# A change to a kernel

A Trainium2 kernel in Tile for eight cores. Each change is traced through the code before it is run; then its result is given, and at the end why.

## The inputs

From the reference program:

~~~python
D_MODEL = 1024
BATCH = 1
SEQ = 1024
DEPTH = 1
RET_HEADS = 4
RET_DK = 128
RET_DV = 256
RET_CHUNK = 128
GLA_HEADS = 4
GLA_DK = 128
GLA_DV = 256
GLA_RANK = 16
GLA_TAU = 16.0
GLA_LOG_GATE_MIN = -1.0
GLA_CHUNK = 64
SWA_Q_HEADS = 16
SWA_KV_HEADS = 4
SWA_HEAD_DIM = 64
SWA_WINDOW = 128
N_BRANCH = 3
BRANCH_WIDTH = RET_HEADS * RET_DV
D_FF = -(-8 * D_MODEL // (3 * 256)) * 256
NORM_EPS = 1e-6
GN_EPS = 1e-5
IN_SPLITS = (
    RET_HEADS * RET_DK, RET_HEADS * RET_DK, RET_HEADS * RET_DV, RET_HEADS * RET_DV,
    GLA_HEADS * GLA_DK, GLA_HEADS * GLA_DK, GLA_HEADS * GLA_DV, GLA_HEADS * GLA_DV, GLA_RANK,
    SWA_Q_HEADS * SWA_HEAD_DIM, SWA_KV_HEADS * SWA_HEAD_DIM, SWA_KV_HEADS * SWA_HEAD_DIM,
    N_BRANCH * D_MODEL,
)
D_IN = sum(IN_SPLITS)
kernel_name = "hybrid_retnet_gla_swa_gated_block"
_drawn_inputs = setup_float32
def setup_float32(seed: int = 0) -> dict:
    key = jax.random.key(0)
    ks = jax.random.split(key, 17)
    f32 = jnp.float32
    def nrm(k, shape, scale):
        return jax.random.normal(k, shape, f32) * scale
    def gain(k, n):
        return 1.0 + nrm(k, (DEPTH, n), 0.05)
    return {
        'x': nrm(ks[0], (BATCH, SEQ, D_MODEL), 1.0),
        'norm_mix_pre': gain(ks[1], D_MODEL),
        'norm_mix_post': gain(ks[2], D_MODEL),
        'w_in': nrm(ks[3], (DEPTH, D_MODEL, D_IN), D_MODEL ** -0.5),
        'ret_norm_w': gain(ks[4], RET_HEADS * RET_DV),
        'ret_norm_b': nrm(ks[5], (DEPTH, RET_HEADS * RET_DV), 0.02),
        'gla_w_alpha2': nrm(ks[6], (DEPTH, GLA_RANK, GLA_HEADS * GLA_DK), GLA_RANK ** -0.5),
        'gla_b_alpha': nrm(ks[7], (DEPTH, GLA_HEADS * GLA_DK), 0.1),
        'gla_norm_w': gain(ks[8], GLA_HEADS * GLA_DV),
        'attn_sinks': nrm(ks[9], (DEPTH, SWA_Q_HEADS), 0.5),
        'w_branch': nrm(ks[10], (DEPTH, N_BRANCH, BRANCH_WIDTH, D_MODEL), BRANCH_WIDTH ** -0.5),
        'w_out': nrm(ks[11], (DEPTH, D_MODEL, D_MODEL), D_MODEL ** -0.5),
        'norm_ffn_pre': gain(ks[12], D_MODEL),
        'norm_ffn_post': gain(ks[13], D_MODEL),
        'ffn_w_gate': nrm(ks[14], (DEPTH, D_MODEL, D_FF), D_MODEL ** -0.5),
        'ffn_w_up': nrm(ks[15], (DEPTH, D_MODEL, D_FF), D_MODEL ** -0.5),
        'ffn_w_down': nrm(ks[16], (DEPTH, D_FF, D_MODEL), D_FF ** -0.5),
    }
def setup_float32(seed=0):
    import zlib
    import numpy as np
    out = dict(_drawn_inputs(seed))
    spreads = {}
    factors = {'ret_norm_b': 4.897, 'attn_sinks': 3.247}
    for name, (base, spread) in spreads.items():
        noise = np.random.default_rng([zlib.crc32(name.encode()), seed]).standard_normal(out[name].shape)
        drawn = base * np.exp(spread * noise) if base else spread * noise
        out[name] = __import__('jax').numpy.asarray(drawn.astype(out[name].dtype))
    for name, factor in factors.items():
        out[name] = (out[name] * factor).astype(out[name].dtype)
    return out
def setup_inputs():
    return {k: jnp.asarray(v).astype(jnp.bfloat16) for k, v in setup_float32(0).items()}
~~~

## The kernel

This version passes the check below. Parts that the changes do not touch are left out, as marked.

~~~python
import math
import concourse.bass as bass
from concourse import mybir
from concourse.replica_groups import get_cc_xor_peer_info
F32 = mybir.dt.float32
BF16 = mybir.dt.bfloat16
I32 = mybir.dt.int32
U8 = mybir.dt.int8
ACT = mybir.ActivationFunctionType
ALU = mybir.AluOpType
AX = mybir.AxisListType
S = 1024
D = 1024
NT = 8
KD = 8
DFF = 2816
NF = DFF // 128
NEG = -1.0e30
GROUP = [list(range(8))]
C_GQ, C_GA, C_SQ, C_SK, C_GATE = 3072, 6144, 6160, 7184, 7696
KB = 1024
Z1 = 87 * KB
Z2 = 127 * KB
ZT = 177 * KB
TOP = 208 * KB - 160
OFF = {}
def _lay(start, items):
    for name, kb in items:
        OFF[name] = int(start)
        start += kb * KB
    return int(start)
# ... lines 32 to 56 left out
_lay(OFF["y"], [("gaT", 2), ("alpha2", 0.25), ("ga_own", 0.25)])
_e = _lay(Z1, [(f"w{a}{i}", 8 if i < 5 else 4) for i in range(6) for a in "gu"])
assert _e <= ZT
_lay(OFF["wg0"], [("every0", 3.5), ("every1", 3.5), ("every2", 3.5), ("every3", 3.5)])
# ... lines 61 to 65 left out
def input_shard_spec():
    head = ("core_b", "hbm")
    return {
        "x": (None, ("core_a", "core_b", "hbm"), None),
        "ret_norm_w": (None, head),
        "ret_norm_b": (None, head),
        "gla_norm_w": (None, head),
        "gla_w_alpha2": (None, None, head),
        "gla_b_alpha": (None, head),
        "attn_sinks": (None, ("core_a", "core_b", "hbm")),
    }
def kernel(tc, ins, outs):
    nc = tc.nc
    out = outs[0]
    ET = mybir.EngineType
    pid_sp = nc.sync.partition_id()
    pid_dve = nc.vector.partition_id()
    pid_act = nc.scalar.partition_id()
    x = ins["x"][0]
    w_in = ins["w_in"][0].rearrange("(k p) c -> p k c", p=128)
# ... lines 86 to 88 left out
    ):
        small = [SMALL0]
        seen = {}
        def kt(shape, dt, name, bufs=1):
            free = math.prod(shape[1:]) * mybir.dt.size(dt)
            off = OFF.get(name, seen.get(name))
            if off is None:
                off = seen[name] = small[0]
                small[0] += -(-free // 32) * 32 * bufs
                assert small[0] <= SMALL1, (name, small[0])
            return keep.tile(shape, dt, name=name, tag=name, bufs=bufs, offset=off)
        def bank(shape, dt=F32, name="mm", tag="mm", bufs=8):
            return psp.tile(shape, dt, name=name, tag=tag, bufs=bufs)
# ... lines 102 to 118 left out
        def h_tile(k, t):
            return hT[k // 2][:, t, k % 2, :]
        def h_half(k, half):
            return hT[k // 2][:, half * 4 : half * 4 + 4, k % 2, :]
        gaT = kt([32, NT, 128], BF16, "gaT")
        kv_all = kt([128, 8, 512], BF16, "kv_all")
        with (
            tc.manual_schedule(engines={ET.PE, ET.Activation, ET.DVE, ET.Pool, ET.SP}),
            tc.collective(
                replica_groups=GROUP,
                shared_outs=[rcvg[:], rcvs[:], rcvl[:], gaT[:], kv_all[:]] + [piece[:] for piece in hT],
                sems=9,
            ) as cc,
        ):
            xcut = ((0, 640), (640, D))
            xo = [kt([128, hi - lo], BF16, f"xo{h}") for h, (lo, hi) in enumerate(xcut)]
            for h, (lo, hi) in enumerate(xcut):
                nc.scalar.dma_start(out=xo[h][:], in_=x[:, lo:hi])
            def feature_tile(k):
                h = k * 128 // xcut[0][1]
                return xo[h][:, k * 128 - xcut[h][0] : (k + 1) * 128 - xcut[h][0]]
            wpre = kt([KD, 128], BF16, "wpre")
            nc.sync.dma_start(
                out=wpre[:], in_=ins["norm_mix_pre"][0].rearrange("(k p) -> k p", p=128)
            )
            wskv = kt([128, KD, 64], BF16, "wskv")
            wga = kt([128, KD, 32], BF16, "wga")
            nc.gpsimd.memset(wga[:], 0.0)
            kv_off = C_SK + (pid_sp % 2) * 256 + (pid_sp // 2) * 64
            nc.sync.dma_start(out=wskv[:], in_=w_in[:, :, bass.ds(kv_off, 64)])
            nc.sync.dma_start(out=wga[:, :, 0:16], in_=w_in[:, :, C_GA : C_GA + 16])
            wsq = kt([128, KD, 128], BF16, "wsq")
            nc.sync.dma_start(out=wsq[:], in_=w_in[:, :, bass.ds(C_SQ + pid_sp * 128, 128)])
            alpha2 = kt([32, 128], BF16, "alpha2")
            nc.gpsimd.memset(alpha2[:], 0.0)
            nc.sync.dma_start(out=alpha2[0:16, :], in_=ins["gla_w_alpha2"][0])
            balpha = kt([128, 1], BF16, "balpha")
            nc.sync.dma_start(out=balpha[:], in_=ins["gla_b_alpha"].rearrange("o p -> p o"))
            sink = kt([128, 2], BF16, "sink")
            nc.sync.dma_start(out=sink[:], in_=ins["attn_sinks"][0:1, :].to_broadcast([128, 2]))
            base_v = (pid_sp // 4) * 3072 + 1024 + (pid_sp % 4) * 256
            wvg = kt([128, KD, 2, 256], BF16, "wvg")
            def load_vg(k):
                for a in range(2):
                    ld = nc.sync.dma_start(
                        out=wvg[:, k : k + 2, a, :],
                        in_=w_in[:, k : k + 2, bass.ds(base_v + 1024 * a, 256)],
                    )
                    first = ld if a == 0 else first
                return first
            load_vg(0)
            def after(ins, sent):
                tc.add_manual_dep(
                    ins.ins, sent.name,
                    mybir.DependencyInfo(
                        mybir.DependencyClass.Sync, mybir.DependencyReason.DATA
                    ),
                    reason="bulk loads behind the messages",
                )
            ones_f = kt([128, 128], BF16, "setup")
            nc.gpsimd.memset(ones_f[:], 1.0)
            nc.gpsimd.memset(mhalf[:], -0.5)
            nc.gpsimd.affine_select(
                out=ident[:], in_=ones_f[:], pattern=[[-1, 128]],
                compare_op=ALU.is_equal, fill=0.0, base=0, channel_multiplier=1,
            )
            scratch = kt([128, 1], F32, "scratch")
            nc.scalar.activation(scratch[:], ident[:, 0:1], ACT.Sqrt)
            smask = kt([128, NT, 128], BF16, "smask")
            nc.vector.memset(smask[:], 1.0)
            nc.vector.memset(smask[:, :, 0:1], 0.0)
            sv = kt([128, NT, 64], BF16, "sv")
            tab = kt([128, 7, 8], F32, "tab")
            nc.gpsimd.memset(tab[:], 0.0)
            nc.gpsimd.memset(tab[:, 0, 0:4], 1.0)
            nc.gpsimd.memset(tab[:, 1, 4:8], 1.0)
            nc.gpsimd.memset(tab[:, 3, 0:4], 1e-5)
            nc.gpsimd.memset(tab[:, 6, 0:4], 1e30)
            nc.gpsimd.memset(tab[:, 3, 4:8], 1e-6)
            rx = kt([128, 8], F32, "ssx")
            jk = kt([128, xcut[0][1]], BF16, "junka")
            nc.scalar.activation(jk[:], xo[0][:], ACT.Square, accum_out=rx[:, 0:1])
            jk = kt([128, D - xcut[0][1]], BF16, "junkv")
            nc.vector.scalar_tensor_tensor(
                out=jk[:], in0=xo[1][:], scalar=1.0, in1=xo[1][:], op0=ALU.mult, op1=ALU.mult,
                accum_out=rx[:, 1:2],
            )
            nc.gpsimd.tensor_scalar(rx[:, 2:3], rx[:, 0:1], 1.0 / D, 1e-6, ALU.mult, ALU.add)
            nc.scalar.activation(
                rx[:, 3:4], rx[:, 1:2], ACT.Sqrt, scale=1.0 / D, bias=rx[:, 2:3]
            )
            warm = bank([128, 512])
            for _ in range(4):
                nc.tensor.matmul(warm[:], lhsT=ident[:], rhs=smask[:, 0:4, :], start=True, stop=True)
            wpre_f = kt([128, KD], F32, "wpre_f")
            wps = bank([128, KD], BF16)
            nc.tensor.transpose(wps[:], wpre[:], ident[0:KD, 0:KD])
            diag = kt([128, 128], BF16, "diag")
            nc.vector.reciprocal(rx[:, 4:5], rx[:, 3:4])
            nc.vector.tensor_scalar_mul(diag[:], ident[:], rx[:, 4:5])
            nc.scalar.copy(wpre_f[:], wps[:])
            incx, hos = [], []
            for i in range(4):
                ho = kt([128, 2, 128], BF16, f"ho{i}")
                for j in range(2):
                    k = 2 * i + j
                    tp = bank([128, 128])
                    nc.tensor.matmul(
                        tp[:], lhsT=feature_tile(k), rhs=diag[:], start=True, stop=True
                    )
                    if j == 0:
                        nc.vector.tensor_scalar_mul(ho[:, j, :], tp[:], wpre_f[:, k : k + 1])
                    else:
                        nc.scalar.activation(
                            ho[:, j, :], tp[:], ACT.Copy, scale=wpre_f[:, k : k + 1]
                        )
                hos.append(ho)
            def send_h(i):
                incx.append(
                    cc.remote_dma_broadcast_einops(
                        hT[i][:], hos[i][:], remote_sem=cc.sems[3 + i],
                        repeat="R p k t -> S p R k t",
                    )
                )
            send_h(0)
            send_h(1)
            gps = bank([32, 128])
            for k in range(KD):
                nc.tensor.matmul(
                    gps[:], lhsT=wga[:, k, :], rhs=hos[k // 2][:, k % 2, :],
                    start=(k == 0), stop=(k == KD - 1),
                )
            ga_own = kt([32, 128], BF16, "ga_own")
            nc.vector.tensor_copy(ga_own[:], gps[:])
            inca = cc.remote_dma_broadcast_einops(
                gaT[:], ga_own[:], remote_sem=cc.sems[7], repeat="R p t -> S p R t"
            )
            send_h(2)
            sent = nc.cur_bb.bb.instructions[-1]
            send_h(3)
            cc.wait_inc(cc.sems[7], inca, acquire=[gaT[:]])
            for i in range(4):
                cc.wait_inc(cc.sems[3 + i], incx[i], acquire=[hT[i][:]])
            for k in range(2, KD, 2):
                ld = load_vg(k)
                if k == 2:
                    after(ld, sent)
            def proj(lhs_of_k, half, m=128):
                ps = bank([m, 512])
                for k in range(KD):
                    nc.tensor.matmul(
                        ps[:].rearrange("p (a c) -> p a c", a=4), lhsT=lhs_of_k(k),
                        rhs=h_half(k, half), start=(k == 0), stop=(k == KD - 1),
                    )
                return slice(half * 512, (half + 1) * 512), ps
            for h in range(2):
                tp = bank([128, 4, 128], BF16)
                for j in range(4):
                    nc.tensor.transpose(tp[:, j, :], feature_tile(h * 4 + j), ident[:])
                nc.scalar.copy(xoT[:, h * 4 : h * 4 + 4, :], tp[:])
            nc.scalar.activation(scratch[:], ident[:, 0:1], ACT.Exp)
            pid_store = nc.partition_id([ET.SP, ET.Activation])
            nc.gpsimd.memset(ones[:], 1.0 / D)
            for c, n in ((2, 64), (4, 32)):
                fc = fold[c][:, 0:n]
                nc.gpsimd.tensor_add(fc, ident[:, 0:n], ident[:, n : 2 * n])
                for j in range(2, c):
                    nc.gpsimd.tensor_add(fc, fc, ident[:, j * n : j * n + n])
                nc.gpsimd.tensor_scalar_mul(fc, fc, 1.0 / D)
                for j in range(1, c):
                    nc.gpsimd.tensor_copy(fold[c][:, j * n : j * n + n], fc)
            nc.gpsimd.memset(eps4[:], 4e-6)
            nc.gpsimd.memset(eps1[:], 1e-6)
            for h in range(4):
                nc.gpsimd.memset(tab[:, 2, h : h + 1], math.log1p(-(2.0 ** (-5 - h))))
            for q in range(16):
                nc.gpsimd.memset(
                    tab[:, 4 + q % 2, q // 2 : q // 2 + 1], -(2.0 ** (-8.0 * (q + 1) / 16))
                )
            cst = kt([128, 7], F32, "cst")
            nc.vector.tensor_copy(
                cst[:], tab[:, :, bass.ds(pid_dve, 1)].rearrange("p a o -> p (a o)")
            )
            sel_ret, sel_gla, zcap, eps_h = (cst[:, i : i + 1] for i in range(4))
            zoff = kt([128, 1], F32, "zoff")
            nc.gpsimd.tensor_copy(zoff[:], balpha[:])
            nc.gpsimd.tensor_add(zoff[:], zoff[:], cst[:, 6:7])
            nsel_ret = kt([128, 1], F32, "nsel_ret")
            nc.gpsimd.tensor_scalar_mul(nsel_ret[:], sel_ret, -1.0)
            hsel = kt([128, 2], F32, "hsel")
            nc.gpsimd.tensor_scalar_mul(hsel[:], cst[:, 0:2], 0.5)
            dist_i = kt([128, 256], I32, "dist_i")
            nc.gpsimd.iota(dist_i[:], pattern=[[-1, 256]], base=128, channel_multiplier=1)
            dist = kt([128, 256], F32, "dist")
            nc.gpsimd.tensor_copy(dist[:], dist_i[:])
            bias = kt([128, 2, 256], F32, "bias")
            for a in range(2):
                nc.gpsimd.tensor_scalar_mul(bias[:, a, :], dist[:], cst[:, 4 + a : 5 + a])
            nc.gpsimd.affine_select(
                out=bias[:], in_=bias[:], pattern=[[0, 2], [-1, 256]],
                compare_op=ALU.is_ge, fill=NEG, base=128, channel_multiplier=1,
            )
            nc.gpsimd.affine_select(
                out=bias[:], in_=bias[:], pattern=[[0, 2], [1, 256]],
                compare_op=ALU.is_ge, fill=NEG, base=-1, channel_multiplier=-1,
            )
            sink_f = kt([128, 2], F32, "sink_f")
            nc.gpsimd.tensor_copy(sink_f[:], sink[:])
            kps = bank([128, 4, 128])
            qps = [bank([128, 4, 128]) for _ in range(2)]
            skT = kt([128, S], BF16, "skT")
            svT = kt([128, 512], BF16, "svT")
            zm = kt([128, S], F32, "zm")
            def log_decay():
                for half in range(2):
                    ps = bank([128, 512])
                    sl = slice(half * 512, (half + 1) * 512)
                    nc.tensor.matmul(
                        ps[:], lhsT=alpha2[:],
                        rhs=gaT[:, half * 4 : half * 4 + 4, :].rearrange("p a c -> p (a c)"),
                        start=True, stop=True,
                    )
                    nc.vector.tensor_scalar(zm[:, sl], ps[:], zoff[:], -16.0, ALU.add, ALU.max)
                nc.scalar.activation(zm[:], zm[:], ACT.Exp, scale=-1.0)
                nc.scalar.activation(zm[:], zm[:], ACT.Ln, bias=1.0)
            def keys_values(i):
                for k in (2 * i, 2 * i + 1):
                    for half in range(2):
                        nc.tensor.matmul(
                            kps[half * 64 : half * 64 + 64, :, :], lhsT=wskv[:, k, :],
                            rhs=h_half(k, half), start=(k == 0), stop=(k == KD - 1),
                        )
            def queries(i):
                for half in range(2):
                    for k in (2 * i, 2 * i + 1):
                        nc.tensor.matmul(
                            qps[half][:], lhsT=wsq[:, k, :], rhs=h_half(k, half),
                            start=(k == 0), stop=(k == KD - 1),
                        )
            keys_values(0)
            queries(0)
            log_decay()
            queries(1)
            keys_values(1)
            keys_values(2)
            queries(2)
            keys_values(3)
            xkv = kt([128, 512], BF16, "xkv")
            kv_made = nc.vector.tensor_copy(xkv[:], kps[:].rearrange("p a c -> p (a c)"))
            inckv = cc.remote_dma_broadcast_einops(
                kv_all[:], xkv[:], remote_sem=cc.sems[8], repeat="R p t -> S p R t"
            )
            cc.wait_inc(cc.sems[8], inckv, acquire=[kv_all[:]])
            queries(3)
            lnw = kt([128, 3, 256], BF16, "lnw")
            for i, nm in enumerate(("ret_norm_w", "ret_norm_b", "gla_norm_w")):
                ld = nc.sync.dma_start(
                    out=lnw[:, i, :], in_=ins[nm][0:1, :].to_broadcast([128, 256])
                )
                if i == 0:
                    after(ld, kv_made.ins)
            base_sp = (pid_sp // 4) * 3072 + (pid_sp % 4) * 128
            wqk = kt([128, KD, 2, 128], BF16, "wqk")
            for a in (1, 0):
                nc.sync.dma_start(
                    out=wqk[:, :, a, :], in_=w_in[:, :, bass.ds(base_sp + 512 * a, 128)]
                )
            wgt = kt([128, KD, 3, 128], BF16, "wgt")
            nc.sync.dma_start(
                out=wgt[:].rearrange("p k n c -> p k (n c)"),
                in_=w_in[:, :, bass.ds(C_GATE + pid_sp * 384, 384)],
            )
            w_eff = kt([128, 256], BF16, "w_eff")
            b_eff = kt([128, 256], BF16, "b_eff")
            w_tmp = kt([128, 256], F32, "w_tmp")
            nc.gpsimd.tensor_scalar_mul(w_tmp[:], lnw[:, 0, :], hsel[:, 0:1])
            nc.gpsimd.tensor_scalar_mul(b_eff[:], lnw[:, 1, :], hsel[:, 0:1])
            cmask = kt([128, 4, 128], U8, "cmask")
            ones_u = kt([128, 4, 128], U8, "ones_u")
            nc.gpsimd.memset(ones_u[:], 1)
            nc.gpsimd.affine_select(
                out=cmask[:], in_=ones_u[:], pattern=[[0, 4], [1, 128]],
                compare_op=ALU.is_ge, fill=0.0, base=0, channel_multiplier=-1,
            )
            AT = kt([128, NT, 128], BF16, "AT")
            nc.gpsimd.memset(AT[:], 0.0)
            def load_branch(n):
                wbr[n] = kt([128, KD, D], BF16, f"wbr{n}")
                nc.sync.dma_start(
                    out=wbr[n][:], in_=ins["w_branch"][0, n].rearrange("(k p) d -> p k d", p=128)
                )
            load_branch(2)
            load_branch(0)
            sqT = kt([128, S], BF16, "sqT")
            for half in range(2):
                sl = slice(half * 512, (half + 1) * 512)
                ps = qps[half][:].rearrange("p a c -> p (a c)")
                nc.scalar.mul(sqT[:, sl], ps, 0.125)
            vt = kt([128, NT, 256], BF16, "vt")
            ga_t = kt([128, NT, 256], BF16, "ga_t")
            gb_t = kt([128, NT, 256], BF16, "gb_t")
            def vg_proj(t):
                ps = bank([128, 2, 256])
                for k in range(KD):
                    nc.tensor.matmul(
                        ps[:].rearrange("p a c -> p (a c)"),
                        lhsT=h_tile(k, t),
                        rhs=wvg[:, k, :, :].rearrange("p a c -> p (a c)"),
                        start=(k == 0), stop=(k == KD - 1),
                    )
                return ps
            def vg_out(t, ps):
                nc.scalar.copy(vt[:, t, :], ps[:, 0, :])
                th = kt([128, 256], BF16, "th", bufs=2)
                nc.scalar.activation(th[:], ps[:, 1, :], ACT.Tanh, scale=0.5)
                gs = kt([128, 256], BF16, "gs", bufs=4)
                nc.vector.scalar_tensor_tensor(
                    out=gs[:], in0=th[:], scalar=1.0, in1=ps[:, 1, :],
                    op0=ALU.add, op1=ALU.mult,
                )
                nc.gpsimd.tensor_mul(ga_t[:, t, :], gs[:], w_eff[:])
                nc.gpsimd.tensor_mul(gb_t[:, t, :], gs[:], b_eff[:])
            class Window:
                def __init__(self, g):
                    self.g = g
                def scores(self):
# ... lines 445 to 450 left out
                    for j2 in range(2):
                        pair = [bank([128, 2, 256]) for _ in range(2)]
                        k0s = [0 if g * 4 + j2 * 2 + jj > 0 else 128 for jj in range(2)]
                        for jj, k0 in enumerate(k0s):
                            n = g * 4 + j2 * 2 + jj
# ... lines 456 to 476 left out
                    )
                def exps(self, lo, hi):
                    for i in range(lo, hi):
                        k0 = 0 if self.g * 4 + i // 2 > 0 else 128
                        nc.scalar.activation(
                            self.P[:, i, k0:], self.L[:, i, k0:], ACT.Exp,
                            bias=self.nm[:, i : i + 1], accum_out=self.sm[:, i : i + 1],
                        )
                    if hi == 8:
                        nc.scalar.activation(self.es[:], self.es[:], ACT.Exp)
                def flip(self):
                    g = self.g
                    self.PT = kt([128, 8, 2, 128], BF16, "PT")
                    for j2 in range(2):
                        pt = bank([128, 4, 2, 128], BF16)
                        for i2 in range(4):
                            i = j2 * 4 + i2
                            for kb in range(2):
                                if g * 4 + i // 2 > 0 or kb == 1:
# ... lines 496 to 498 left out
                                    )
                        if g == 0 and j2 == 0:
                            nc.scalar.copy(self.PT[:, 0:2, 1, :], pt[:, 0:2, 1, :])
                            nc.scalar.copy(self.PT[:, 2:4, :, :], pt[:, 2:4, :, :])
                        else:
                            nc.scalar.copy(self.PT[:, j2 * 4 : j2 * 4 + 4, :, :], pt[:])
                def values(self):
                    g = self.g
                    po = bank([128, 8, 64])
                    for i in range(8):
                        n = g * 4 + i // 2
                        for kb in range(0 if n > 0 else 1, 2):
                            nc.tensor.matmul(
                                po[:, i, :], lhsT=self.PT[:, i, kb, :], rhs=sv[:, n - 1 + kb, :],
# ... lines 513 to 520 left out
                def emit(self):
                    pt = bank([128, 4, 128], BF16)
                    for j in range(4):
                        nc.tensor.transpose(
                            pt[:, j, :],
                            self.ob[:, 2 * j : 2 * j + 2, :].rearrange("p a d -> p (a d)"), ident[:],
                        )
                    nc.scalar.copy(msgs[:, self.g * 4 : (self.g + 1) * 4, :], pt[:])
# ... lines 529 to 535 left out
            for half in range(2):
                sl, hs = slice(half * 512, (half + 1) * 512), slice(half * 64, half * 64 + 64)
                for eng, pid, a in ((nc.vector, pid_dve, 0), (nc.scalar, pid_act, 1)):
                    copy = eng.tensor_copy if a == 0 else eng.copy
                    copy(
                        skT[a * 64 : a * 64 + 64, sl],
# ... lines 542 to 587 left out
            def k_proj(half):
                sl, ps = proj(lambda k: wqk[:, k, 1, :], half)
                nc.vector.tensor_mul(kiT[:, sl], ps[:], einv[:, sl])
            def q_proj(half):
                sl, ps = proj(lambda k: wqk[:, k, 0, :], half)
                nc.vector.scalar_tensor_tensor(
                    out=qdT[:, sl], in0=ps[:], scalar=128.0 ** -0.5, in1=edec[:, sl],
                    op0=ALU.mult, op1=ALU.mult,
                )
# ... lines 597 to 612 left out
            def flip_k():
                pst = bank([128, NT, 128], BF16)
                for c in range(NT):
                    nc.tensor.transpose(pst[:, c, :], kiT[:, c * 128 : (c + 1) * 128], ident[:])
                nc.vector.tensor_copy(kit[:], pst[:])
            def intra(g):
                ps = bank([128, 4, 128])
                for j in range(4):
                    sl = slice((g * 4 + j) * 128, (g * 4 + j + 1) * 128)
                    nc.tensor.matmul(
                        ps[:, j, :], lhsT=kiT[:, sl], rhs=qdT[:, sl], start=True, stop=True
                    )
                nc.vector.copy_predicated(AT[:, g * 4 : (g + 1) * 4, :], cmask[:], ps[:])
            def state(c):
# ... lines 627 to 629 left out
                if c == 0:
                    nc.vector.tensor_copy(st[:], ps[:])
                else:
                    nc.vector.scalar_tensor_tensor(
                        out=st[:], in0=lin["st"][:], scalar=fs[:, c - 1 : c], in1=ps[:],
# ... lines 635 to 658 left out
            def head_stats(g):
                cs = slice(2 * g, 2 * g + 2)
                m2 = kt([128, 2], F32, "m2", bufs=2)
                nc.vector.scalar_tensor_tensor(
                    out=m2[:], in0=mv[:, cs, 0], scalar=sel_gla, in1=mv[:, cs, 0],
                    op0=ALU.mult, op1=ALU.mult,
                )
                nc.vector.scalar_tensor_tensor(
                    out=m2[:], in0=m2[:], scalar=eps_h, in1=mv[:, cs, 1],
                    op0=ALU.add, op1=ALU.add,
                )
                nc.gpsimd.tensor_tensor(rs[:, cs], m2[:], mhalf[:, 0:2], ALU.pow)
            def head_scale(g):
# ... lines 672 to 677 left out
                for j in range(2):
# ... lines 679 to 683 left out
                    )
                    lin["y", g].append(y)
            def head_gate(g):
                for j in range(2):
                    c, y = 2 * g + j, lin["y", g][j]
                    nc.vector.tensor_mul(y[:], y[:], ga_t[:, c, :])
                for j in range(2):
                    c, y = 2 * g + j, lin["y", g][j]
                    nc.vector.tensor_add(y[:], y[:], gb_t[:, c, :])
            def head_flip(g):
                tp = bank([128, 2, 2, 128], BF16)
                for j in range(2):
                    for b in range(2):
                        nc.tensor.transpose(
                            tp[:, j, b, :], lin["y", g][j][:, b * 128 : (b + 1) * 128], ident[:]
                        )
                nc.scalar.copy(msgl[:, 2 * g : 2 * g + 2, :, :], tp[:])
            def gates(n, half):
                _, ps = proj(lambda k: wgt[:, k, n, :], half)
                nc.scalar.activation(
                    msgg[:, half * 4 : (half + 1) * 4, n, :],
                    ps[:].rearrange("p (a c) -> p a c", a=4), ACT.Tanh, scale=0.5,
                )
            FG = [(0, 4), (4, 4), (8, 4), (12, 4), (16, 4), (20, 2)]
# ... lines 708 to 711 left out
            def load_ffn(i):
                f0, nf = FG[i]
                for d, v_, a in ((wg, vg, "g"), (wu, vu, "u")):
                    d[i] = kt([128, KD, nf * 128], BF16, f"w{a}{i}")
                    yield nc.sync.dma_start(out=d[i][:], in_=v_[:, :, f0 * 128 : (f0 + nf) * 128])
            def load_down(i):
                f0, nf = FG[i]
                wd[i] = kt([128, nf, D], BF16, f"wd{i}")
                return nc.sync.dma_start(out=wd[i][:], in_=vd[:, f0 : f0 + nf, :])
            wout = kt([128, KD, D], BF16, "wout")
            nc.sync.dma_start(
                out=wout[:], in_=ins["w_out"][0].rearrange("(k p) d -> p k d", p=128)
            )
            load_branch(1)
            for c, wp in wpost.items():
                n, w = 128 // c, D // c
                for j in range(c):
                    nc.sync.dma_start(
                        out=wp[j * n : j * n + n, :],
                        in_=ins["norm_ffn_post"][0:1, j * w : j * w + w].to_broadcast([n, w]),
                    )
            for tl, nm in ((wpostT, "norm_mix_post"), (wpre2T, "norm_ffn_pre")):
                nc.sync.dma_start(out=tl[:], in_=ins[nm][0].rearrange("(k p) -> p k", p=128))
            flip_k()
            w1.flip()
# ... lines 737 to 794 left out
        with tc.manual_schedule(engines={ET.PE, ET.Activation, ET.DVE, ET.Pool}):
            one = ident[:, 0:1]
            scratch = kt([128, 1], F32, "scratch")
            tc.keep_in_program_order(nc.scalar.activation(scratch[:], one, ACT.Sqrt))
            HT = 64
            halves = (slice(0, HT), slice(HT, 128))
            wpost_e = kt([128, KD, HT], BF16, "wpost_e")
            wpre2_e = kt([128, KD, HT], BF16, "wpre2_e")
            for e, w in ((wpost_e, wpostT), (wpre2_e, wpre2T)):
                tc.keep_in_program_order(
                    nc.gpsimd.tensor_copy(e[:], w[:].unsqueeze(2).to_broadcast([128, KD, HT]))
                )
            mT = kt([128, KD, 128], BF16, "mT")
            ms = kt([128, KD, 128], F32, "ms")
            x1T = kt([128, KD, 128], BF16, "x1T")
            h2T = kt([128, KD, 128], BF16, "h2T")
            lo4, hi4, all8 = slice(0, 4), slice(4, 8), slice(0, 8)
            def branch(n, ps, dbs, sl):
                for j, db in enumerate(range(dbs.start, dbs.stop)):
                    for k in range(KD):
                        rhs = rcvs[:, k, sl] if n == 2 else rcvl[:, n * 4 + k // 2, k % 2, sl]
                        nc.tensor.matmul(
                            ps[:, j, :], lhsT=wbr[n][:, k, db * 128 : (db + 1) * 128], rhs=rhs,
                            start=(k == 0), stop=(k == KD - 1),
                        )
            def gated(n, ps, dbs, sl, dst):
                nc.vector.scalar_tensor_tensor(
                    out=dst, in0=rcvg[:, n * 8 + dbs.start : n * 8 + dbs.stop, sl], scalar=1.0,
                    in1=ps, op0=ALU.add, op1=ALU.mult,
                )
            def product(n, row, dbs, adder=nc.gpsimd):
                ps = bank([128, 4, HT])
                branch(n, ps, dbs, row.sl)
                mm2 = kt([128, 4, HT], F32, "mm2", bufs=4)
                at = (slice(None), dbs, row.sl)
                def gate():
                    gated(n, ps[:], dbs, row.sl, mm2[:])
                def add():
                    if n == 0:
                        adder.tensor_add(ms[at], ms[at], mm2[:])
                    else:
                        nc.vector.tensor_add(mT[at], ms[at], mm2[:])
                return gate, add
            class Row:
                def __init__(self, a):
                    self.a, self.sl = a, halves[a]
                def w_out(self):
                    self.y = bank([128, KD, HT])
                    for ks in (range(0, 4), range(4, KD)):
                        for db in range(KD):
                            for k in ks:
                                nc.tensor.matmul(
                                    self.y[:, db, :], lhsT=wout[:, k, db * 128 : (db + 1) * 128],
                                    rhs=mT[:, k, self.sl], start=(k == 0 and db == 0),
                                    stop=(k == KD - 1 and db == KD - 1),
                                )
                def square(self, src):
                    self.sq = kt([128, KD, HT], BF16, "sg", bufs=2)
                    nc.scalar.activation(self.sq[:], src, ACT.Square)
                def mean(self, eps):
                    ps = bank([128, HT])
                    for k in range(KD):
                        nc.tensor.matmul(
                            ps[:], lhsT=ones[:], rhs=self.sq[:, k, :],
                            start=(k == 0), stop=(k == KD - 1),
                        )
                    self.q = kt([128, HT], F32, "rq", bufs=2)
                    nc.scalar.activation(self.q[:], ps[:], ACT.Sqrt, bias=eps[:])
                def rstd(self):
                    self.r = kt([128, HT], BF16, "rb", bufs=2)
                    with nc.allow_low_precision(reason="scales a bf16 row"):
                        nc.vector.reciprocal(self.r[:], self.q[:])
                def normed(self, out, x, n):
                    nc.vector.tensor_mul(
                        out, x, self.r[:].unsqueeze(1).to_broadcast([128, n, HT])
                    )
                def weigh(self):
                    self.square(self.y[:])
                    self.yw = kt([128, KD, HT], BF16, "ywT", bufs=2)
                    nc.vector.tensor_mul(self.yw[:], self.y[:], wpost_e[:])
                def residual(self):
                    x1 = x1T[:, :, self.sl]
                    self.rstd()
                    self.normed(self.yw[:], self.yw[:], KD)
                    nc.vector.tensor_add(x1, self.yw[:], xoT[:, :, self.sl])
                    self.square(x1)
                def weigh2(self):
                    self.x1w = kt([128, KD, HT], BF16, "x1wT", bufs=2)
                    nc.vector.tensor_mul(self.x1w[:], x1T[:, :, self.sl], wpre2_e[:])
                def finish(self):
                    self.rstd()
                    for ks in (lo4, hi4):
                        self.normed(h2T[:, ks, self.sl], self.x1w[:, ks, :], 4)
            for dbs in (lo4, hi4):
                ps = bank([128, 4, 128])
                branch(2, ps, dbs, slice(0, 128))
                gated(2, ps[:], dbs, slice(0, 128), ms[:, dbs, :])
            ra, rb = Row(0), Row(1)
            for n in (0, 1):
                for dbs in (lo4, hi4):
                    for step in product(n, ra, dbs):
                        step()
            ra.w_out()
            ra.weigh()
            for step in product(0, rb, lo4):
                step()
            ra.mean(eps4)
            g0, a0 = product(0, rb, hi4, nc.vector)
            g1, a1 = product(1, rb, lo4)
            ra.residual()
            g0()
            g1()
            a1()
            a0()
            g2, a2 = product(1, rb, hi4)
            g2()
            a2()
            ra.mean(eps1)
            ra.weigh2()
            rb.w_out()
            ra.finish()
            rb.weigh()
            hid = kt([128, NF, 128], BF16, "hid")
            class Group:
                def __init__(self, i, sl=slice(0, 128)):
                    self.i, self.sl, self.n = i, sl, sl.stop - sl.start
                    self.p = {}
                def mm(self, a):
                    w = (wg, wu)[a][self.i]
                    if self.n == 128:
                        self.p[a] = bank([128, 4, 128])
                    else:
                        if a == 0:
                            self.both = bank([128, 2, 4, self.n])
                        self.p[a] = self.both[:, a, :, :]
                    for j in range(FG[self.i][1]):
                        for k in range(KD):
                            nc.tensor.matmul(
                                self.p[a][:, j, :], lhsT=w[:, k, j * 128 : (j + 1) * 128],
                                rhs=h2T[:, k, self.sl], start=(k == 0), stop=(k == KD - 1),
                            )
                def act(self):
                    f0, nf = FG[self.i]
                    sg = kt([128, 4, self.n], BF16, "sg", bufs=2)
                    nc.scalar.activation(sg[:, 0:nf, :], self.p[0][:, 0:nf, :], ACT.Silu)
                    nc.vector.tensor_mul(
                        hid[:, f0 : f0 + nf, self.sl], sg[:, 0:nf, :], self.p[1][:, 0:nf, :]
                    )
            early = [Group(i, ra.sl) for i in (4, 1, 0)]
            early[0].mm(0)
            rb.mean(eps4)
            rb.residual()
            early[0].mm(1)
            early[1].mm(0)
            rb.weigh2()
            early[1].mm(1)
            rb.mean(eps1)
            rb.finish()
            early[2].mm(0)
            early[2].mm(1)
            for g in early:
                g.act()
            for i in (4, 1, 0):
                g = Group(i, rb.sl)
                for a in range(2):
                    g.mm(a)
                g.act()
            for i in (2, 3, 5):
                g = Group(i)
                for a in range(2):
                    g.mm(a)
                g.act()
            tc.keep_in_program_order(nc.scalar.activation(scratch[:], one, ACT.Sqrt))
            class Last:
                def __init__(self, i, t0, n):
                    self.i, self.sl, self.n = i, slice(t0, t0 + n), n
                    self.parts, self.w = 128 // n, D * n // 128
                    self.ps = bank([128, self.w])
                    self.r = kt([128, 2], F32, "n3", bufs=2)
                    self.s = kt([128, 1], BF16, "n3s", bufs=2)
                def residual(self):
                    tp = bank([128, self.w // 128, 128], BF16)
                    for j in range(self.w // 128):
                        for c in range(self.parts):
                            nc.tensor.transpose(
                                tp[c * self.n : c * self.n + self.n, j, :],
                                x1T[:, c * self.w // 128 + j, self.sl], ident[:],
                            )
                    self.x1 = kt([128, self.w], BF16, f"x1f{self.i}")
                    nc.scalar.copy(self.x1[:], tp[:].rearrange("p j c -> p (j c)"))
                def mm(self, fr):
                    for f in fr:
                        for c in range(self.parts):
                            nc.tensor.matmul(
                                self.ps[c * self.n : c * self.n + self.n, :],
                                lhsT=hid[:, f, self.sl],
                                rhs=wd[f // 4][:, f % 4, c * self.w : c * self.w + self.w],
                                start=(f == 0), stop=(f == NF - 1),
                            )
                def square(self):
                    jk = kt([128, self.w], BF16, "sg", bufs=2)
                    with nc.allow_low_precision(reason="partial sums enter a bf16 product"):
                        nc.scalar.activation(
                            jk[:], self.ps[:], ACT.Square, accum_out=self.s[:]
                        )
                    self.yw = kt([128, self.w], F32, f"yw{self.i}")
                    nc.vector.tensor_mul(self.yw[:], self.ps[:], wpost[self.parts][:])
                def finish(self):
                    ms_ = bank([128, 1])
                    nc.tensor.matmul(
                        ms_[:], lhsT=fold[self.parts][:], rhs=self.s[:], start=True, stop=True
                    )
                    nc.scalar.activation(self.r[:, 0:1], ms_[:], ACT.Sqrt, bias=eps1[:])
                    nc.vector.reciprocal(self.r[:, 1:2], self.r[:, 0:1])
                    for lo in range(0, self.w, 256):
                        cs = slice(lo, lo + 256)
                        nc.vector.scalar_tensor_tensor(
                            out=fin[self.i][:, cs], in0=self.yw[:, cs], scalar=self.r[:, 1:2],
                            in1=self.x1[:, cs], op0=ALU.mult, op1=ALU.add,
                        )
            batches = ((0, 64), (64, 32), (96, 32))
            fin = [kt([128, D * n // 128], BF16, f"fin{i}") for i, (_, n) in enumerate(batches)]
            lasts = [Last(i, t0, n) for i, (t0, n) in enumerate(batches)]
            for last in lasts:
                last.residual()
            for i, last in enumerate(lasts):
                f0 = 0
                if i > 0:
                    f0 = 6 if i == 1 else 8
                    last.mm(range(0, f0))
                    lasts[i - 1].finish()
                last.mm(range(f0, NF))
                last.square()
            lasts[-1].finish()
        sends = ((0, 0), (0, 256), (1, 0), (2, 0))
        every = [kt([128, 7, 256], BF16, f"every{h}") for h in range(len(sends))]
        with tc.collective(
            replica_groups=GROUP, shared_outs=[e[:] for e in every], sems=len(sends)
        ) as cc:
            for arm in tc.SwitchCoreId([ET.Pool]):
                rank = arm.logical % 8
                if rank == 0:
                    cc.wait_entry_barrier(synchronizes=[])
                    for h in range(len(sends)):
                        cc.wait_inc(cc.sems[h], 80, acquire=[every[h][:]])
                else:
                    peer = get_cc_xor_peer_info(arm.logical, rank, node_id_4=arm.node_id_4)
                    for h, (i, lo) in enumerate(sends):
                        cc.remote_dma(
                            every[h][:, rank - 1, :], fin[i][:, lo : lo + 256], remote_sem=cc.sems[h],
                            pid=peer.peer_pid, routing_id=peer.peer_routing_id,
                            dma_engine_mask=peer.peer_dma_mask,
                        )
            with tc.If(pid_store == 0):
                for h, (i, lo) in enumerate(sends):
                    t0, n = batches[i]
                    parts = 128 // n
                    rows = out[0].rearrange("(r t) (c d) -> c t r d", r=8, c=parts)[
                        :, t0 : t0 + n, :, :
                    ]
                    final = i == len(batches) - 1
                    if lo == 0:
                        eng = nc.scalar if final else nc.sync
                        eng.dma_start(out=rows[:, :, 0, :], in_=fin[i][:])
                    for c in range(parts):
                        eng = nc.scalar if final and 2 * c >= parts else nc.sync
                        eng.dma_start(
                            out=rows[c, :, 1:8, lo : lo + 256],
                            in_=every[h][c * n : c * n + n, :, :],
                        )
~~~

## The check

Each version is built for the chip and then run in the instruction-level simulator with its race detector on. The run must end, and the outputs must be finite and agree with the reference within bounds. A version can fail by a data race, a semaphore race, a deadlock, NaN or inf, wrong values, a read of memory that it has not written, or a refusal by the build. The simulator fills memory that was never written with NaN and refuses most reads of bytes that still belong to an earlier tile. Tile gives a tile its slot at its first write; tiles of one tag take their slots in the order in which the code first writes them, while other ready work may be reordered; a deadlock over slots is found when the kernel is built.

## Change 1, to the kernel above

~~~diff
--- before.py
+++ after.py
@@ -277,7 +277,6 @@
                     nc.tensor.transpose(tp[:, j, :], feature_tile(h * 4 + j), ident[:])
                 nc.scalar.copy(xoT[:, h * 4 : h * 4 + 4, :], tp[:])
             nc.scalar.activation(scratch[:], ident[:, 0:1], ACT.Exp)
-            pid_store = nc.partition_id([ET.SP, ET.Activation])
             nc.gpsimd.memset(ones[:], 1.0 / D)
             for c, n in ((2, 64), (4, 32)):
                 fc = fold[c][:, 0:n]
@@ -964,6 +963,8 @@
                 for a in range(2):
                     g.mm(a)
                 g.act()
+                if i == 2:
+                    pid_store = nc.partition_id([ET.SP, ET.Activation])
             tc.keep_in_program_order(nc.scalar.activation(scratch[:], one, ACT.Sqrt))
             class Last:
                 def __init__(self, i, t0, n):
@@ -1053,12 +1054,16 @@
                         :, t0 : t0 + n, :, :
                     ]
                     final = i == len(batches) - 1
+                    stores = []
                     if lo == 0:
-                        eng = nc.scalar if final else nc.sync
-                        eng.dma_start(out=rows[:, :, 0, :], in_=fin[i][:])
+                        stores.append(nc.sync.dma_start(out=rows[:, :, 0, :], in_=fin[i][:]))
                     for c in range(parts):
-                        eng = nc.scalar if final and 2 * c >= parts else nc.sync
-                        eng.dma_start(
-                            out=rows[c, :, 1:8, lo : lo + 256],
-                            in_=every[h][c * n : c * n + n, :, :],
-                        )
+                        eng = nc.scalar if final and c % 2 else nc.sync
+                        stores.append(
+                            eng.dma_start(
+                                out=rows[c, :, 1:8, lo : lo + 256],
+                                in_=every[h][c * n : c * n + n, :, :],
+                            )
+                        )
+                    for store in stores:
+                        tc.keep_in_program_order(store)
~~~

### Trace

1. Hunks in order.
   - Hunk 1 removes `pid_store = nc.partition_id([ET.SP, ET.Activation])` from the first scheduled block, just after the `ACT.Exp` warm-up on `scratch`. It touches a register value on SP and ACT only.
   - Hunk 2 adds the same call in the loop `for i in (2, 3, 5)`, under `if i == 2`, in the second block, whose list is `engines={ET.PE, ET.Activation, ET.DVE, ET.Pool}`.
   - Hunk 3 rewrites the stores in `with tc.If(pid_store == 0)`. The engine of the own-row store becomes always `nc.sync`, the scalar share of the last batch becomes `c % 2`, and every store is collected and given to `tc.keep_in_program_order`. The memory touched is `fin[i]`, `every[h]` and `out`. No pool tag, shape or semaphore number changes.

2. Hunk 1, the removed line. Question: does some line between the old and the new place read `pid_store`? In the printed code the only read is `with tc.If(pid_store == 0)`, after both blocks. The earlier dynamic slices use `pid_sp`, `pid_dve` and `pid_act`, which are made at the top of `kernel`. Lines 737 to 794 are left out and cannot be ruled on. No wait goes away with the call, since it names no tile and no semaphore.

3. Hunk 2, Python scope. The loop runs i = 2, 3, 5. At i = 2 `Group(2)` is built, `mm(0)`, `mm(1)` and `act()` are traced, and the test holds, so the name is bound once. At i = 3 and i = 5 the test is false. `kernel` is one function and loops and `with` blocks open no scope, so the later `tc.If` finds the name. The loops over `lasts` and `sends` rebind `i` only afterwards. That closes the naming.

4. Hunk 2, the neighbours on ACT. Before the call in code order stands `nc.scalar.activation(sg..., ACT.Silu)` of group 2. After it come the Silu of groups 3 and 5, then the pinned `ACT.Sqrt` on `scratch`. Could a register read disturb an activation's table or its data? The call writes a register, not SBUF or PSUM, and takes no activation function. The slots of `sg` (bufs=2) and of the `mm` banks (bufs=8) are unaffected, because no tile is allocated by it. ACT loses some time there, but nothing waits on that time for correctness.

5. Hunk 2, the SP half. SP is absent from the second block's engine list, whereas the first block had `ET.SP`. Question: can the SP read then land after its use, or in some place where the register is stale? The use is the condition of the `tc.If`, which needs the value on SP and ACT, and that `If` is traced in a later region. `pid_sp = nc.sync.partition_id()` is taken outside every scheduled block, so an SP read of this kind does not depend on being in a listed block. The read has no tile input, so moving it earlier is harmless too. The core's number is constant, so the value is the same whenever it is read. No printed line makes an unlisted engine in such a block an error.

6. Hunk 3, which bytes go where. `sends = ((0, 0), (0, 256), (1, 0), (2, 0))`, and `batches = ((0, 64), (64, 32), (96, 32))`.
   - h = 0: i = 0, n = 64, parts = 2, columns 0 to 255 of each 512-wide part. `final` is False, so the own-row store and both `c` stores go to SP: three stores, with partitions 0:64 and 64:128 of `every[0]`.
   - h = 1: i = 0, lo = 256. There is no own-row store. Two stores on SP read the same partitions of `every[1]`.
   - h = 2: i = 1, n = 32, parts = 4, width 256. The own row plus c = 0..3, five stores, all on SP.
   - h = 3: i = 2, `final` is True. The own row goes on SP, c = 0 and 2 on SP, c = 1 and 3 on ACT. Before, the own row and c = 2, 3 were on ACT.
   
   Every slice `every[h][c * n : c * n + n, :, :]` keeps its source and `rows[c, :, 1:8, lo : lo + 256]` its destination. All 1024 output rows are still written: r = 0 by `rows[:, :, 0, :]`, r = 1..7 by the others.

7. Do any two stores overlap now that their engines differ? The tokens are 0:64, 64:96 and 96:128 for i = 0, 1, 2. Within a batch, c gives different columns, lo gives 0:256 or 256:512 inside a 512 part, and r = 0 is disjoint from 1:8. The destinations are disjoint, so the fact that two DMAs are not ordered by their engine does not matter here. All stores only read `fin` and `every`.

8. Is the data ready when a store starts? `cc.wait_inc(cc.sems[h], 80, acquire=[every[h][:]])` on the Pool arm of rank 0 is the write that each `every[h]` store depends on, and it is unchanged. `fin[i]` is written by the `scalar_tensor_tensor` in `finish` on DVE; the store reads `fin[i][:]`, a tracked tile. The count 80 and the seven senders are not touched. These dependencies go by the tiles, not by the issuing engine, so moving the last own-row store from ACT to SP keeps them. DMAs from SP and ACT are both legal for SBUF to HBM, with no cast: `fin` and `every` are BF16, and `out` had the same stores.

9. Hunk 3, the pinned order. Can it form a cycle? On SP it is h = 0, 1, 2, 3; on ACT it is c = 1 then c = 3 of h = 3. An SP store of h = 1 may wait for `cc.sems[1]`, whose increments come from the other cores. Those send from their Pool arms after their own `fin`, and their sends never wait on core 0's stores. On core 0 the Pool arm waits `sems[0]` to `sems[3]` in the same order as the stores, and `lasts` finish in order 0, 1, 2. So a pinned store only waits on earlier work.

10. The pin's call form. `after(ld, ...)` uses `.ins` on a `dma_start` result, so `dma_start` returns the same kind of handle, and `keep_in_program_order` elsewhere takes the result of `nc.scalar.activation` or `nc.gpsimd.tensor_copy` directly. Here it gets the result of `dma_start`, but the pin is applied after several stores are traced and outside any `tc.manual_schedule`, inside a `tc.If`. Nothing printed uses it there. A builder check against that would be a refusal; no line shows one.

11. Weighing. The memory accesses are the same set on other issuing engines, disjoint in `out`, and held by the acquire of `every[h]` and by the writes of `fin`. The constant register value cannot go stale. The riskiest new access is the own-row store of the last batch on SP, closed by the tracked write of `fin[2]` in `finish`. What remains is the builder's handling of the pin outside a scheduled block and of the SP read in a block that does not list SP, neither shown to fail. The forecast is a pass, with a build refusal as the main alternative.

Verdict before the run: it passes the check (chance of passing: 74 in 100).

### Result

The version deadlocked.

~~~text
concourse.bass_interp.DeadlockException: Deadlock detected!
Core 0, ins I-4629, InstDMACopy from kernel.py::1059 deadlocked waiting for instruction I-4631, InstDMACopy from kernel.py::1063 to start in instruction I-4629
Core 0, ins I-4630, InstDMACopy from kernel.py::1063 deadlocked waiting for instruction I-4631, InstDMACopy from kernel.py::1063 to start in instruction I-4630
Core 0, ins I-4631, InstDMACopy from kernel.py::1063 deadlocked waiting for instruction I-4630, InstDMACopy from kernel.py::1063 to start in instruction I-4631
Core 0, ins I-4634, InstDMACopy from kernel.py::1059 deadlocked waiting for instruction I-4638, InstDMACopy from kernel.py::1063 to start in instruction I-4634
Core 0, ins I-4638, InstDMACopy from kernel.py::1063 deadlocked waiting for instruction I-4637, InstDMACopy fr
~~~

## Trying a fix

In each of the first three entries one store on core 0 waits for another to start. I-4629 is the own-row store of h = 0 (line 1059); I-4630 and I-4631 are c = 0 and c = 1 (line 1063), all on SP. I-4629 and I-4630 wait for I-4631, and I-4631 waits for I-4630: a cycle. For h = 2, I-4634 waits for I-4638, and I-4638 for I-4637; the message is cut there. Each target is the latest other store traced when `for store in stores:` applies the pins, so the late call likely ties each store to that one. Step 10 noted the late pins but expected at most a refusal. The repair can pin each store before the next is traced, which keeps the order and engines that the change chose. All printed earlier pins are made that way.

~~~diff
--- before.py
+++ after.py
@@ -1055,10 +1055,11 @@
                     ]
                     final = i == len(batches) - 1
-                    stores = []
                     if lo == 0:
-                        stores.append(nc.sync.dma_start(out=rows[:, :, 0, :], in_=fin[i][:]))
+                        tc.keep_in_program_order(
+                            nc.sync.dma_start(out=rows[:, :, 0, :], in_=fin[i][:])
+                        )
                     for c in range(parts):
                         eng = nc.scalar if final and c % 2 else nc.sync
-                        stores.append(
+                        tc.keep_in_program_order(
                             eng.dma_start(
                                 out=rows[c, :, 1:8, lo : lo + 256],
@@ -1066,4 +1067,2 @@
                             )
                         )
-                    for store in stores:
-                        tc.keep_in_program_order(store)
~~~

Each pin is now made when its store is the newest one traced, so its order edge can point only to an earlier store and no cycle can form. The slices, engines and the count of 80 stay as they are. The risk is the first pin inside the `tc.If`, which may look for a predecessor in an earlier region, and a fault in the moved `pid_store` read that the deadlock hid. Both look small, because the build already accepted pins on these stores. Chance of passing: 86 in 100.

The patched version passed the check.

The run confirms that pins made one by one at issue build and pass; the patched version was not run on a chip. It cures the fault and gives up nothing of the change. The moved `pid_store` read and the new engines passed only together with the pins, so none is proven alone. The forecast's "the build already accepted pins on these stores" is false: the failing build stopped while ordering them.

## Why change 1 failed

A pin has to be made while its store is the newest one traced on its engine, so that its order edge can only point back. The rule is read from the waits in the message and borne out by the passing run; how the call picks its target remains likely. Before the change these stores carried no pin, and the earlier pins in the printed code were each made at issue.

On a chip. The build stops while the instructions are being ordered, so no program exists and nothing reaches a chip.

The trace in hindsight. Step 9 went wrong. It concluded that "a pinned store only waits on earlier work", assuming that the pin follows the order of the `dma_start` lines whenever it is called. It checked semaphores and data, never the moment of the call.

The printed code gave a contrast: `tc.keep_in_program_order(nc.scalar.activation(scratch[:], one, ACT.Sqrt))` and the `nc.gpsimd.tensor_copy` uses both pin at issue. Walking h = 0 by hand, with three stores traced before the first pin, would have raised the question of what that first pin is ordered after.

Step 9 also says the Pool arm "waits" on the four semaphores in order, and step 8 calls the `cc.wait_inc` line a write. `cc.wait_inc` executes nothing by default; later accesses to the acquired buffers wait.

The remaining doubts of step 11, the pin outside a scheduled block and the SP read in a block not listing SP, are both in the patched version, which passes.

To carry over. When a change adds `tc.keep_in_program_order`, check that each call is made right after its own instruction is traced, before the next one on that engine. In this change the first pin came before any other store was pinned, and it was still tied to a later store.
